# A change to a kernel

A Trainium2 kernel in raw Bass for eight cores. Each change is traced through the code before it is run; then its result is given, and at the end why.

## The inputs

From the reference program:

~~~python
D_MODEL = 2048
BATCH = 8
SEQ = 2048
DEPTH = 2
N_A_LAYERS = DEPTH // 2
N_B_LAYERS = DEPTH - N_A_LAYERS
NH_A = 8
DK_A = D_MODEL // 2 // NH_A
DV_A = D_MODEL // NH_A
QK_A = NH_A * DK_A
V_A = NH_A * DV_A
CONV_A = 4
CHUNK = 64
A_IN_COLS = 2 * QK_A + 3 * V_A + 2 * NH_A
NH_B = 16
DH_B = 128
W_B = NH_B * DH_B
QBLOCK = 128
ALPHA = (2.0 * DEPTH) ** 0.25
BETA = (8.0 * DEPTH) ** -0.25
LN_EPS = 1e-5
kernel_name = "yoco_mlstm_stickbreaking_hybrid"
def setup_inputs(seed: int = 0) -> dict:
    key = jax.random.key(seed)
    ks = jax.random.split(key, 16)
    f32 = jnp.float32
    nrm = lambda k, shape: jax.random.normal(k, shape, f32)
    x = nrm(ks[0], (BATCH, SEQ, D_MODEL))
    a_w_in = nrm(ks[1], (N_A_LAYERS, D_MODEL, A_IN_COLS)) * D_MODEL ** -0.5
    i_bias = 0.1 * nrm(ks[2], (N_A_LAYERS, NH_A))
    f_bias = jnp.linspace(3.0, 6.0, NH_A, dtype=f32)[None, :] + 0.1 * nrm(ks[3], (N_A_LAYERS, NH_A))
    a_gate_b = jnp.concatenate([i_bias, f_bias], axis=-1)
    a_conv_w = nrm(ks[4], (N_A_LAYERS, CONV_A, 2 * QK_A)) * CONV_A ** -0.5
    a_conv_b = 0.01 * nrm(ks[5], (N_A_LAYERS, 2 * QK_A))
    a_head_g = 1.0 + 0.02 * nrm(ks[6], (N_A_LAYERS, V_A))
    a_w_out = nrm(ks[7], (N_A_LAYERS, V_A, D_MODEL)) * (V_A ** -0.5) * BETA
    a_ln_g = 1.0 + 0.02 * nrm(ks[8], (N_A_LAYERS, D_MODEL))
    a_ln_b = 0.02 * nrm(ks[9], (N_A_LAYERS, D_MODEL))
    kv_w = nrm(ks[10], (D_MODEL, 2 * W_B)) * D_MODEL ** -0.5
    b_w_in = nrm(ks[11], (N_B_LAYERS, D_MODEL, 2 * W_B)) * D_MODEL ** -0.5
    b_w_out = nrm(ks[12], (N_B_LAYERS, W_B, D_MODEL)) * (W_B ** -0.5) * BETA
    b_ln_g = 1.0 + 0.02 * nrm(ks[13], (N_B_LAYERS, D_MODEL))
    b_ln_b = 0.02 * nrm(ks[14], (N_B_LAYERS, D_MODEL))
    return {"x": x, "a_w_in": a_w_in, "a_gate_b": a_gate_b, "a_conv_w": a_conv_w, "a_conv_b": a_conv_b,
            "a_head_g": a_head_g, "a_w_out": a_w_out, "a_ln_g": a_ln_g, "a_ln_b": a_ln_b,
            "kv_w": kv_w, "b_w_in": b_w_in, "b_w_out": b_w_out, "b_ln_g": b_ln_g, "b_ln_b": b_ln_b}
~~~

## The kernel

This version passes the check below. Parts that the changes do not touch are left out, as marked.

~~~python
import contextlib
import math
import numpy as np
import concourse.bass as bass
import concourse.mybir as mybir
from concourse.bass_utils import run_bass_kernel_spmd
F32 = mybir.dt.float32
BF16 = mybir.dt.bfloat16
AF = mybir.ActivationFunctionType
ALU = mybir.AluOpType
AX = mybir.AxisListType
S = 2048
D = 2048
KC = 16
NT = 16
NH_A = 8
NH_B = 16
NN = NH_A * NT
# ... lines 19 to 22 left out
K = 1024
SCALE = 128.0 ** -0.5
# ... lines 25 to 31 left out
class Plan:
# ... lines 33 to 48 left out
    def e(self, *a):
        self.ev.append(a)
# ... lines 51 to 56 left out
    def qk_block(self, h, w, tb, first=False):
# ... lines 58 to 66 left out
        self.pend.append(j)
        if tb == 3 and 2 <= h < NH_A - 2:
            self.e("ldqk", h + 2, w)
        yield None
    def flush_silu(self):
        while self.pend:
            j = self.pend.pop(0)
            self.sil.append(j)
            self.e("silu", j)
    def abreast(self, gens):
        for _ in range(4):
            for g in gens:
                next(g)
    def g_tile(self, m, first=False):
        self.gbank.append(self.bank() if first else (1, 7)[m % 2])
        for c in range(0, KC, 4):
            self.e("g", m, c, c + 4)
            if c + 4 < KC:
                yield None
        self.slot[m] = x = min(y for y in range(self.slots) if y not in self.busy)
        self.busy[x] = m
        self.slotof.setdefault(x, []).append(m)
        self.e("gx", m)
        yield None
    def v_tile(self, m, first=False):
        self.vbank.append(self.bank() if first else 2)
        for c in range(0, KC, 8):
            self.e("v", m, c, c + 8)
            if c + 8 < KC:
                yield None
        self.e("vx", m)
        yield None
    def gv_stream(self):
# ... lines 100 to 106 stand in the diff
                    self.e("ldwoa", 2, -1)
    def free_slots(self, low):
        return max((self.slotof[x][-1] for x in self.slotof if x >= low), default=-1) if not any(x >= low for x in self.busy) else None
    def qk_stream(self):
        for h in range(2, NH_A):
            for tb in range(4):
                for w in range(2):
                    yield from self.qk_block(h, w, tb)
        self.e("ldwoa", 3, -1)
    def out_stream(self, X):
        o = self.out[X]
        for t in range(NT):
            self.ldx(X, t)
            self.e("needmid", X, t)
# ... lines 121 to 126 stand in the diff
            self.ldx(X, t + 1)
            for nb in range(4):
                q = 4 * t + nb
                self.ombank[X].append(o["banks"][q % len(o["banks"])])
                for c in range(0, KC, 4):
                    self.e("om", X, q, c, c + 4)
                    if c + 4 < KC:
                        yield None
                was, o["ev"] = o["ev"], q
                if was is not None:
                    self.e("ev", X, was)
                if not o["defer"] or nb == 3:
                    self.e("ev", X, q)
                    o["ev"] = None
                if nb in (1, 2) and o["fin"]:
                    self.finish(X, *o["fin"].pop(0))
                if nb == 2:
                    self.ldx(X, t + 2)
                if nb < 3:
                    yield None
            if X == "A" and self.xtp:
                self.e("xt", self.xtp.pop(0))
            self.e("norm", X, t)
            o["fin"] = [(t, 0), (t, 1)]
            if t == NT - 1:
                for f in o["fin"]:
                    self.finish(X, *f)
            yield None
    def finish(self, X, t, hf):
        i, q = t % 3, self.out[X]["q"]
        self.yst[X][t, hf] = (q, f"{X}y{i}{hf}{q}", self.nth(f"{X}y{i}{hf}{q}"))
        self.e("fin", X, t, hf)
        if X == "A" and hf == 1:
            self.xtp.append(t)
    def ldx(self, X, t):
        o = self.out[X]
        if t >= NT or t <= o["loaded"] or t > o["maxx"]:
# ... lines 164 to 169 left out
    def ld_mid(self, t):
        if t < NT and t > self.midl:
            self.midl = t
            self.e("ldmid", t)
# ... lines 174 to 190 left out
                order = [(0, 0), (0, 1), (0, 2), (1, 0), (1, 1), (1, 2), (0, 3), (1, 3)] + order[8:]
            for k, tb in order:
                j = len(self.pj)
                self.pj.append((h, "KQVZ"[k], tb))
                self.pjbank.append(self.pbank[j % len(self.pbank)])
                for c in range(0, KC, 4):
                    self.e("pj", j, c, c + 4)
                    if c + 4 < KC:
                        yield None
                if tb == 3:
                    self.ldwr(4 * h + k + 4)
                self.e("px", j)
                yield None
                if k == 3 and h == NH_B - 1 and tb < 2:
                    self.e("preload", tb)
                if k == 3 and tb == 3:
                    yield h
    def ldwr(self, u):
        if u < 64:
            self.e("ldwr", u)
    def bpull(self, n):
        for _ in range(n):
            if self.bdone >= NH_B - 1:
                return
            got = next(self.bstream, None)
            if got is not None:
                self.bdone = got
    def build(self):
        e = self.e
        self.out = {X: dict(banks=[1, 2, 3, 7] if X == "A" else [4, 5], ev=None, fin=[], defer=False, loaded=-1,
                            maxx=0 if X == "A" else NT, q="sp") for X in "AB"}
        self.xtp, self.midl = [], -1
        self.gst = {"done": -1, "loaded": 1, "used": -1}
# ... lines 224 to 231 stand in the diff
                e("gif", tb)
                self.flush_silu()
            else:
                e("gif", tb)
                if tb == 3:
                    e("gate1")
                for x, (h, w) in enumerate(heads):
                    for _ in self.qk_block(h, w, tb, True):
                        pass
                    if x:
                        was = self.pend.pop(0)
                        self.sil.append(was)
                        e("silu", was)
                    if tb == 3 and x < 3:
# ... lines 246 to 251 stand in the diff
                e("ldqk", 2, 0)
                e("ldqk", 2, 1)
                e("ldqk", 3, 0)
                e("ldqk", 3, 1)
            tiles = range(4 * tb, 4 * tb + 4)
            if tb == 0:
                self.abreast([self.g_tile(m, True) for m in tiles])
                gens = [self.v_tile(m, True) for m in tiles]
                for _ in range(2):
                    for g in gens:
                        next(g)
            else:
                for m in tiles:
                    for _ in self.g_tile(m, True):
                        pass
                    if m == 13:
                        e("gate5")
# ... lines 269 to 274 stand in the diff
        for i in range(2):
            e("ktr", i)
        e("sc", 0)
        e("kp", 0)
        given = 0
        for n in range(NN + 1):
            want = min(672, (516 * (n + 1)) // 100 if n < 100 else 516 + 6 * (n - 99)) - given
            given += want
            def fill(x):
                for _ in range(x):
                    next(gvs, None)
            if n + 1 < NN:
                e("sc", n + 1)
            if given < 672 or want:
                fill(want // 2)
            else:
                self.opfill("A", 1)
            if n + 1 < NN:
                e("kp", n + 1)
            if n < NN:
                e("st", n)
            if n >= 1:
                e("ob", n - 1)
            if given < 672 or want:
                fill(want - want // 2)
            else:
                self.opfill("A", 4 if n < NN else 3)
            if n >= 1:
                e("oc", n - 1)
            if n < NN:
                e("oa", n)
                del self.busy[self.slot[n]]
            self.flush_silu()
            if n >= 4:
                next(qks, None)
                next(qks, None)
            if n >= NN - 2 and n < NN:
# ... lines 312 to 320 stand in the diff
                    e("ldwoa", nb, self.free_slots(low))
                    self.slots = low
                    del woa[nb]
            if n == 120:
                self.ld_mid(0)
                self.ldx("A", 0)
            if n == 125:
                e("ldln", "A")
        assert not woa and given == 672
        self.bdone, self.bstream = -1, self.proj_stream()
        self.pbank = [4, 5, 1, 2, 3, 6]
        self.out["A"]["banks"] = [1, 2, 3, 7, 6, 4, 5]
        self.out["A"]["maxx"] = NT
        self.ldwr(0)
        self.ldwr(1)
        self.pull("A", 100000)
        self.ldwr(2)
        self.ldwr(3)
        self.bpull(24)
        e("xt", self.xtp.pop(0))
        self.bpull(8)
        self.pbank = [4, 5, 6]
        e("crossinit")
        while self.bdone < 0:
            self.bpull(1)
        last = False
        oB = self.out["B"]
        oB["defer"], oB["q"] = True, "pool"
        for k in range(NUN + 2):
            quota = 0
            if k < NUN:
                h = UNITS[k][0]
                while self.bdone < h:
# ... lines 354 to 370 left out
            elif last:
# ... lines 372 to 420 left out
        oB["defer"], oB["q"] = False, "sp"
# ... lines 422 to 428 left out
silu ACT has a q/k block in QT or KT
# ... lines 430 to 438 left out
gm POOL has an o/z tile's product times the head norm's scale
hg DVE has halved the scale of a head's norm
sc PE has a chunk's scores
stm DVE has a chunk's weighted scores
kp ACT has a chunk's weighted keys
num PE has a chunk's numerators
st PE has a chunk's state update
c32 DVE has the new state
cb ACT has the new state in bf16
oa DVE steps of a chunk's head norm, six each
rs POOL has a chunk's root
mk ACT has a chunk's mixed tile
pj PE has a cross projection block in its bank
pk ACT has moved a K, Q or V block
# ... lines 453 to 476 left out
        self.eng, self.sem, self.seen = eng, sem, {}
    def wait_ge(self, name, v):
        if v > self.seen.get(name, 0):
            self.seen[name] = v
            self.eng.wait_ge(self.sem(name), v)
def build():
# ... lines 483 to 489 left out
    a_g = dt_in("a_g", [NH_A, 128, KC, 512])
    a_v = dt_in("a_v", [NH_A, 128, KC, 256])
# ... lines 492 to 502 left out
    mid_a = nc.dram_tensor("mid_a", [NT, 128, D], BF16).ap()
    mid_b = nc.dram_tensor("mid_b", [4, 128, KC, 512], BF16).ap()
    plan = Plan()
    with contextlib.ExitStack() as es:
# ... lines 507 to 510 left out
        def sem(name):
            if name not in sems:
                sems[name] = es.enter_context(nc.semaphore("s_" + name))
            return sems[name]
        for line in SEMS.split("\n"):
            if line:
                sem(line.split()[0])
        def mv(lo, cols, dt=BF16):
            nb = cols * (2 if dt == BF16 else 4)
            ap = M[:, lo // 2:(lo + nb) // 2]
            return ap if dt == BF16 else ap.bitcast(dt)
        class Bump:
            def __init__(self, lo, hi):
                self.p, self.hi = lo, hi
            def __call__(self, cols, dt=BF16):
                lo = self.p
                self.p += (cols * (2 if dt == BF16 else 4) + 31) // 32 * 32
                assert self.p <= self.hi, (self.p, self.hi)
                return mv(lo, cols, dt)
        def w16(lo, cols):
            return mv(lo, KC * cols).rearrange("p (c n) -> p c n", c=KC)
        al = Bump(205 * K + 640, 207 * K)
        IDB = al(128)
        MASKC = al(128, F32)
        STATS = [al(24, F32) for i in range(2)]
        MV = [al(2, F32) for i in range(2)]
        LS = [al(4, F32) for i in range(2)]
        NH = al(1, F32)
        XTv = mv(0, 4 * KC * 512).rearrange("p (b c j) -> p b c j", b=4, c=KC)
        WAG = [w16((64 + 24 * i) * K, 512) for i in range(2)]
        WAV = [w16((80 + 24 * i) * K, 256) for i in range(2)]
        WQK = [w16((112 + 4 * i) * K, 128) for i in range(4)]
        QT = mv(160 * K, 8 * 512).rearrange("p (b j) -> p b j", b=8)
        KT = mv(168 * K, 8 * 512).rearrange("p (b j) -> p b j", b=8)
        al = Bump(176 * K, 205 * K + 640)
        UB = [al(515, F32) for i in range(2)]
        ACC = [al(512, F32) for i in range(2)]
        VX = [al(VW) for i in range(4)] + [mv(160 * K - 1600 * (i + 1), VW) for i in range(15)]
# ... lines 549 to 556 stand in the diff
        STM = [al(128) for i in range(2)]
        KP = [al(128) for i in range(2)]
        WW = al(128, F32)
        FL = al(128, F32)
        DB = al(128, F32)
        PRT = al(80, F32)
        HALO = al(12, F32).rearrange("p (s k) -> p s k", s=4)
        Z3 = al(4, F32)
        BST = [al(6, F32) for i in range(2)]
        BMV = [al(2, F32) for i in range(2)]
        SS = [al(8, F32) for i in range(2)]
        al = Bump(128 * K, 160 * K - 15 * 1600)
        WGI = al(KC * 16).rearrange("p (c n) -> p c n", c=KC)
        ID32 = al(128, F32)
        ONE32 = al(128, F32)
        GB = al(16, F32)
        GI = al(128, F32)
        SPF = al(128, F32)
        BP = al(128, F32)
        AA = al(128, F32)
        TMP = al(128, F32)
        SMX = al(2, F32)
        ROW = al(512, F32)[0:1, :].rearrange("p (a b) -> p a b", a=4)
        SCN = al(3 * 136, F32)[0:1, :]
        SD0, SD1, SR2 = (SCN[:, 136 * i:136 * (i + 1)] for i in range(3))
# ... lines 582 to 588 stand in the diff
        VVs = [mv(144 * K + 4 * K * i, S).rearrange("p (t n) -> p t n", t=NT) for i in range(2)]
        VT = mv(152 * K, S)
        MS = [mv(156 * K + K * i, 512) for i in range(3)]
        SZ = [mv(80 * K + 2 * K * i, 512, F32) for i in range(NSZ)]
        al = Bump(176 * K, 205 * K + 640)
        U = [al(514, F32) for i in range(NU)]
        P = [al(514, F32) for i in range(NP)]
        A = [al(512) for i in range(6)] + [mv((106 + i) * K, 512) for i in range(4)]
        atl = [(al.p + 31) // 32 * 32, 160 * K, 164 * K]
        AT = [mv(lo, 2048).rearrange("p (j q) -> p j q", j=4) for lo in atl]
        al.p = atl[0] + 4 * K
        ZM = al(514)
        ZZ = al(2)
        WOBL = [64, 68, 72, 76, 90, 94, 98, 102, 120, 124, 144, 152, 112, 116, 168, 172]
        WOB = [mv(lo * K, 4 * 512).rearrange("p (c n) -> p c n", c=4) for lo in WOBL]
        MIDG = [w16(16 * i * K, 512) for i in range(2)]
        SCR = {"A": [[mv(lo, D // 2, F32) for lo in los] for los in
                     ((176 * K, 180 * K), (160 * K, 164 * K), (184 * K + 512, 188 * K + 512))],
               "B": [[mv(lo * K, D // 2, F32) for lo in los] for los in ((48, 52), (56, 60), (128, 136))]}
        LNG = {"A": mv(88 * K, D, F32), "B": mv(32 * K, D, F32)}
        LNB = {"A": mv(96 * K, D, F32), "B": mv(40 * K, D, F32)}
        XB = [mv((104 + 4 * i) * K, D) for i in range(2)]
        def sts(n):
            return n + 1 - (n + 1) // NT
        def kqv(j):
            return sum(kind != "Z" for _, kind, _ in plan.pj[:j + 1])
        def ms_before(z):
            return z // 3 - (z == 63)
        pjord = {p: j for j, p in enumerate(plan.pj)}
        kqvs = [kqv(j) for j in range(len(plan.pj))]
        zs_ = [j + 1 - kqvs[j] for j in range(len(plan.pj))]
        def before(m):
            x = plan.slotof[plan.slot[m]]
# ... lines 622 to 624 left out
        def blk(n):
            h, t = n // NT, n % NT
            return h, t, (4 * h + t // 4) % 8, slice((t % 4) * 128, (t % 4 + 1) * 128), t * 8 + h
        def tensor():
            pe, P_ = Engine(nc.tensor, sem), nc.tensor
            held = {}
            def take(bank, kind, x):
# ... lines 632 to 635 left out
                elif was == "ca":
                    pe.wait_ge("ca", y)
                elif was == "g":
                    pe.wait_ge("ge", y + 1)
                elif was == "v":
                    pe.wait_ge("ve", y + 1)
                elif was == "sc":
                    pe.wait_ge("stm", y + 1)
                elif was == "num":
                    pe.wait_ge("oa", 6 * y + 5)
                elif was == "st":
                    pe.wait_ge("c32", sts(y))
                elif was in ("omA", "omB"):
                    pe.wait_ge(was[2] + "ev", 2 * y + 1)
                elif was == "pj":
# ... lines 651 to 654 left out
                elif was == "fz":
                    pe.wait_ge("us", y + 1)
                elif was == "mix":
                    pe.wait_ge("mx", y + 1)
                elif was == "tp":
# ... lines 660 to 662 left out
            def qk(j, lo, hi):
# ... lines 664 to 666 left out
                if lo == 0:
# ... lines 668 to 670 left out
                for c in range(lo, hi):
# ... lines 672 to 704 left out
            def g(m, lo, hi):
                h, t = m // NT, m % NT
                bank = plan.gbank[m]
                if lo == 0:
# ... lines 709 to 711 left out
                for c in range(lo, hi):
# ... lines 713 to 718 left out
            def v(m, lo, hi):
                h, t = m // NT, m % NT
                bank = plan.vbank[m]
                if lo == 0:
                    take(bank, "v", m)
                    if h:
                        pe.wait_ge(f"d_wav{h % 2}", 16 * ((h + 1) // 2))
                for c in range(lo, hi):
                    if h == 0:
                        pe.wait_ge(f"d_v0{c // 8}", 16)
                    mm = P_.matmul(PS[bank][:, 0:256], lhsT=XTv[:, t // 4, c, (t % 4) * 128:(t % 4 + 1) * 128],
                                   rhs=WAV[h % 2][:, c, :], start=(c == 0), stop=(c == KC - 1))
                if hi == KC:
                    mm.then_inc(sem("vp"), 1)
            def sc(n):
                h, t, b, sl, col = blk(n)
                take(0, "sc", n)
                for w in range(2):
                    pe.wait_ge("silu", silord[plan.qkord[h, w, t // 4]] + 1)
                P_.matmul(PS[0][:, 0:128], lhsT=KT[:, b, sl], rhs=QT[:, b, sl], start=True, stop=True).then_inc(sem("sc"), 1)
            def st(n):
                h, t, b, sl, col = blk(n)
                nb = 4 + n % 2
                take(nb, "num", n)
                pe.wait_ge("stm", n + 1)
                pe.wait_ge("ve", n + 1)
                pe.wait_ge("iv", 2)
                mm = P_.matmul(PS[nb][:, 0:257], lhsT=STM[n % 2], rhs=VX[plan.slot[n]], start=True, stop=(t == 0))
                if t > 0:
                    pe.wait_ge("cb", sts(n - 1))
                    mm = P_.matmul(PS[nb][:, 0:257], lhsT=QT[:, b, sl], rhs=CB, start=False, stop=True)
                mm.then_inc(sem("num"), 1)
                if t < NT - 1:
                    take(6, "st", n)
                    pe.wait_ge("kp", n + 1)
                    P_.matmul(PS[6][:, 0:257], lhsT=KP[n % 2], rhs=VX[plan.slot[n]], start=True, stop=True).then_inc(sem("st"), 1)
            def om(X, q, lo, hi):
                t, nb = q // 4, q % 4
                bank = plan.ombank[X][q]
# ... lines 758 to 764 stand in the diff
                        pe.wait_ge("mx", 60 + t // 4 + 1)
                    else:
# ... lines 767 to 773 stand in the diff
                            pe.wait_ge("d_wob2", 32)
                        if nb == 3:
                            pe.wait_ge("d_wob3", 64)
                        lhsT = MIDG[t // 4 % 2][:, c, (t % 4) * 128:(t % 4 + 1) * 128]
                        rhs = WOB[4 * nb + c // 4][:, c % 4, :]
                    mm = P_.matmul(PS[bank][:, :], lhsT=lhsT, rhs=rhs, start=(c == 0), stop=(c == KC - 1))
                if hi == KC:
                    mm.then_inc(sem(X + "om"), 1)
            def pj(j, lo, hi):
                h, kind, tb = plan.pj[j]
                u = 4 * h + "KQVZ".index(kind)
                bank = plan.pjbank[j]
                if lo == 0:
                    take(bank, "pj", j)
                    pe.wait_ge(f"d_wr{u % 4}", 16 * (u // 4 + 1))
                    for p in range(2):
                        pe.wait_ge(f"d_x1t{p}", 16 * (2 * tb + 2))
                for c in range(lo, hi):
                    mm = P_.matmul(PS[bank][:, :], lhsT=WR[u % 4][:, c, :], rhs=XTv[:, tb, c, :],
                                   start=(c == 0), stop=(c == KC - 1))
                if hi == KC:
                    mm.then_inc(sem("pj"), 1)
            def fz(k, i):
                h, gq, sb = UNITS[k]
                n, w = 4 * k + i, width(k, i)
                take(n % 3, "fz", n)
                pe.wait_ge("pk", kqvs[pjord[h, "Q", gq]])
                pe.wait_ge("pk", kqvs[pjord[h, "K", sb]])
                t0 = gq * 512 + i * 128
                P_.matmul(PS[n % 3][:, 0:w], lhsT=QTs[h % 2][:, t0:t0 + 128],
                          rhs=KTs[h % 2][:, sb * 512:sb * 512 + w], start=True, stop=True).then_inc(sem("zf"), 1)
            tbuf = [PT, PS[6][:, :].bitcast(BF16)]
            def tp(k, pr):
# ... lines 807 to 834 left out
            own = dict(qk=qk, gif=gif, gate2=gate2, gate3=gate3, gate4=gate4, gate5=gate5, g=g, v=v, sc=sc,
                       st=st, om=om, pj=pj, fz=fz, tp=tp, av=av)
# ... lines 837 to 839 left out
        def scalar():
            ac, A_ = Engine(nc.scalar, sem), nc.scalar
            def qkx(j):
# ... lines 843 to 845 left out
                if tb == 0:
                    ac.wait_ge("iv", 5)
                    A_.copy(out=UB[u][:, 0:3], in_=Z3[:, 0:3]).then_inc(sem("u"), 1)
                else:
                    ac.wait_ge("u", ucum[plan.qkord[h, w, tb - 1] + 1])
                    A_.copy(out=UB[u][:, 0:3], in_=HALO[:, hl, :]).then_inc(sem("u"), 1)
                ac.wait_ge("qk", j + 1)
                A_.copy(out=UB[u][:, 3:515], in_=PS[bank][:, :]).then_inc(sem("u"), 1)
                if tb < 3:
                    ac.wait_ge("u", ucum[j] + 1)
                    A_.copy(out=HALO[:, hl, :], in_=PS[bank][:, 509:512]).then_inc(sem("u"), 1)
            def silu(j):
                h, w, tb = plan.qk[j]
                b = (4 * h + tb) % 8
                ac.wait_ge("acc", 4 * (j + 1))
                if h >= 2:
                    ac.wait_ge("num", NT * (h - 2) + 4 * tb + 4)
                A_.activation(out=(QT, KT)[w][:, b, :], in_=ACC[j % 2], func=AF.Silu).then_inc(sem("silu"), 1)
            def gate1():
                ac.wait_ge("cv", 1)
                A_.activation(out=TMP, in_=SPF, func=AF.Exp, scale=-1.0).then_inc(sem("ca"), 1)
                ac.wait_ge("ca", 1)
                A_.activation(out=SPF, in_=TMP, func=AF.Ln, bias=1.0, scale=1.0).then_inc(sem("ca"), 1)
            def gate5():
                ac.wait_ge("cv", 12)
                A_.activation(out=WW, in_=TMP, func=AF.Exp, bias=-0.5 * math.log(128.0), scale=1.0).then_inc(sem("ca"), 1)
                ac.wait_ge("cv", 13)
                A_.activation(out=FL, in_=BP, func=AF.Exp).then_inc(sem("ca"), 1)
                A_.activation(out=DB, in_=PS[7][:, 128:256], func=AF.Exp).then_inc(sem("ca"), 1)
            def gx(m):
                p, x = m % 2, plan.slot[m]
                ac.wait_ge("g", m + 1)
                ac.wait_ge("gt", m - 1)
                ac.wait_ge("oa", 6 * before(m) + 6)
                A_.activation(out=GT[x], in_=PS[plan.gbank[m]][:, 0:256], func=AF.Tanh, scale=0.5)
                A_.activation(out=GZ[p], in_=PS[plan.gbank[m]][:, 256:512], func=AF.Silu).then_inc(sem("ge"), 1)
            def vx(m):
                x, y = plan.slot[m], before(m)
                ac.wait_ge("vp", m + 1)
                if y >= 0 and y % NT < NT - 1:
                    ac.wait_ge("st", sts(y))
                elif y >= 0:
                    ac.wait_ge("num", y + 1)
                A_.copy(out=VX[x][:, 0:256], in_=PS[plan.vbank[m]][:, 0:256]).then_inc(sem("ve"), 1)
# ... lines 890 to 900 stand in the diff
                    ac.wait_ge("c32", sts(n))
                    ac.wait_ge("num", n + 1)
                    ac.wait_ge("ca", 5)
                    A_.activation(out=CB, in_=C32, func=AF.Copy, scale=DB[:, col + 8:col + 9]).then_inc(sem("cb"), 1)
# ... lines 905 to 912 stand in the diff
                for hf in range(2):
                    seg = SCR[X][t % 3][hf]
                    A_.activation(out=seg, in_=seg, func=AF.Identity, bias=LS[p][:, 3:4],
                                  scale=LS[p][:, 1:2]).then_inc(sem(X + "xn"), 1)
            def fin(X, t, hf):
                if X == "A":
                    ac.wait_ge("Afin", 2 * (2 * t + hf) + 2)
                    ac.wait_ge(f"d_x1t{t % 2}", 16 * (t // 2))
                    if t == 0:
                        ac.wait_ge("vp", NN)
                    A_.copy(out=XB[t % 2][:, hf * 1024:(hf + 1) * 1024], in_=SCR[X][t % 3][hf]).then_inc(sem("Axb"), 1)
            def px(j):
                h, kind, tb = plan.pj[j]
                bank = plan.pjbank[j]
                bsl = slice(tb * 512, (tb + 1) * 512)
                ac.wait_ge("pj", j + 1)
                if kind == "Z":
                    z = 4 * h + tb
                    ac.wait_ge("mx", z - NSZ + 1)
                    if z < NSZ:
                        ac.wait_ge("Aom", 64)
                    A_.activation(out=SZ[z % NSZ], in_=PS[bank][:, :], func=AF.Sigmoid).then_inc(sem("sg"), 1)
                elif kind == "V":
                    ac.wait_ge(f"d_vt{tb}", 16 * h)
                    ac.wait_ge("Aom", 64)
                    A_.copy(out=VT[:, bsl], in_=PS[bank][:, :]).then_inc(sem("pk"), 1)
                else:
                    ac.wait_ge("Aom", 64)
                    ac.wait_ge("zf", 40 * (h - 1))
                    A_.copy(out=(KTs if kind == "K" else QTs)[h % 2][:, bsl], in_=PS[bank][:, :]).then_inc(sem("pk"), 1)
            def fz(k, i):
                n, w = 4 * k + i, width(k, i)
                ac.wait_ge("zf", n + 1)
                ac.wait_ge("sn", n - NU + 1)
                A_.activation(out=U[n % NU][:, 512 - w:512], in_=PS[n % 3][:, 0:w], func=AF.Sigmoid,
                              scale=-SCALE).then_inc(sem("us"), 1)
            tbuf = [PT, PS[6][:, :].bitcast(BF16)]
            def tp(k, pr):
# ... lines 951 to 953 left out
                for jj in range(2):
                    j = 2 * pr + jj
                    f0 = j * 128 if sb == gq else 0
                    cp = A_.copy(out=AT[k % NAT][:, j, f0:512], in_=tbuf[pr][:, jj * 512 + f0:(jj + 1) * 512])
# ... lines 958 to 960 left out
            own = dict(qkx=qkx, silu=silu, gate1=gate1, gate5=gate5, gx=gx, vx=vx, kp=kp, st=st, ob=ob, norm=norm,
# ... lines 962 to 965 left out
        def vector():
# ... lines 967 to 977 left out
            def hgs(h):
# ... lines 979 to 994 left out
            def gate1():
# ... lines 996 to 998 left out
                V.tensor_tensor(out=SPF.rearrange("p (t h) -> p t h", h=8), in0=g3[:, :, 8:16],
                                in1=GB[:, 8:16].unsqueeze(1).broadcast_to([128, NT, 8]), op=ALU.add).then_inc(sem("cv"), 1)
                V.tensor_tensor(out=GI.rearrange("p (t h) -> p t h", h=8), in0=g3[:, :, 0:8],
                                in1=GB[:, 0:8].unsqueeze(1).broadcast_to([128, NT, 8]), op=ALU.add).then_inc(sem("cv"), 1)
# ... lines 1003 to 1036 left out
            def sc(n):
                h, t, b, sl, col = blk(n)
                ve.wait_ge("sc", n + 1)
                ve.wait_ge("ca", 3)
                ve.wait_ge("num", n - 1)
                V.scalar_tensor_tensor(out=STM[n % 2], in0=PS[0][:, 0:128], scalar=WW[:, col:col + 1],
                                       in1=MASKC, op0=ALU.mult, op1=ALU.mult).then_inc(sem("stm"), 1)
            def st(n):
                h, t, b, sl, col = blk(n)
                if t == NT - 1:
                    return
                ve.wait_ge("st", sts(n))
                ve.wait_ge("cb", sts(n) - 1)
                if t == 0:
                    V.tensor_copy(out=C32, in_=PS[6][:, 0:257]).then_inc(sem("c32"), 1)
                else:
                    ve.wait_ge("ca", 5)
                    ve.wait_ge("c32", sts(n) - 1)
                    V.scalar_tensor_tensor(out=C32, in0=C32, scalar=DB[:, col:col + 1], in1=PS[6][:, 0:257],
                                           op0=ALU.mult, op1=ALU.add).then_inc(sem("c32"), 1)
            def oa(n):
                h, t, b, sl, col = blk(n)
                p, nb = n % 2, 4 + n % 2
                ss = lambda i: SS[p][:, i:i + 1]
                ve.wait_ge("num", n + 1)
                V.bn_stats(out=BST[p], in_=PS[nb][:, 0:256]).then_inc(sem("oa"), 1)
                ve.wait_ge("cv", 14)
                V.tensor_scalar(out=ss(4), in0=PS[nb][:, 256:257], scalar1=-1.0, scalar2=FL[:, col:col + 1],
                                op0=ALU.mult, op1=ALU.max).then_inc(sem("oa"), 1)
                ve.wait_ge("oa", 6 * n + 2)
                V.tensor_scalar(out=ss(0), in0=PS[nb][:, 256:257], scalar1=ss(4), scalar2=RT_EPS,
                                op0=ALU.max, op1=ALU.mult).then_inc(sem("oa"), 1)
                V.bn_aggr(out=BMV[p], in_=BST[p]).then_inc(sem("oa"), 1)
                ve.wait_ge("oa", 6 * n + 4)
                ve.wait_ge("mk", n - 1)
                ve.wait_ge("gm", n + 1)
                V.scalar_tensor_tensor(out=HB[p], in0=PS[nb][:, 0:256], scalar=BMV[p][:, 0:1], in1=GT[plan.slot[n]],
                                       op0=ALU.subtract, op1=ALU.mult).then_inc(sem("oa"), 1)
                V.scalar_tensor_tensor(out=ss(1), in0=ss(0), scalar=ss(0), in1=BMV[p][:, 1:2],
                                       op0=ALU.mult, op1=ALU.add).then_inc(sem("oa"), 1)
            def ev(X, q):
                t, nb = q // 4, q % 4
                seg = SCR[X][t % 3][nb // 2][:, (nb % 2) * 512:(nb % 2 + 1) * 512]
                ve.wait_ge(X + "om", q + 1)
                _, slot, v = plan.xld[X][t, nb // 2]
# ... lines 1082 to 1085 left out
                V.bn_stats(out=STATS[t % 2][:, nb * 6:(nb + 1) * 6], in_=seg).then_inc(sem(X + "ev"), 1)
# ... lines 1087 to 1113 left out
            def crossinit():
                for q in range(NT):
# ... lines 1116 to 1125 left out
            rev = lambda ap, lo, hi: ap[:, lo:hi][:, ::-1]
# ... lines 1127 to 1167 left out
            own = dict(hgs=hgs, qkx=qkx, gate1=gate1, gate2=gate2, gate3=gate3, gate4=gate4, gate5=gate5, gx=gx, sc=sc, st=st,
                       oa=oa, ev=ev, norm=norm, fin=fin, px=px, crossinit=crossinit, sn=sn, sb=sb, mix=mix)
# ... lines 1170 to 1172 left out
        def load_x(q, X, t):
            for hf in range(2):
# ... lines 1175 to 1186 left out
                elif t == 0:
                    q.wait_ge("silu", 64)
                elif t <= 2:
                    q.wait_ge("num", NN)
                    q.wait_ge("oa", 6 * NN)
                    q.wait_ge("gt", NN)
                    q.wait_ge("st", sts(NN - 1))
# ... lines 1194 to 1201 left out
        def gpsimd():
# ... lines 1203 to 1215 left out
            def ldg(h):
                if h >= 2:
                    po.wait_ge("g", NT * (h - 1))
                G.dma_start(out=WAG[h % 2], in_=a_g[h]).then_inc(sem(f"d_wag{h % 2}"), 16)
                if h >= 2:
                    po.wait_ge("vp", NT * (h - 1))
                G.dma_start(out=WAV[h % 2], in_=a_v[h]).then_inc(sem(f"d_wav{h % 2}"), 16)
            WQ0 = mv(112 * K, 4 * KC * 128).rearrange("p (s n) -> p s n", s=4)
# ... lines 1224 to 1247 left out
            po.wait_ge("d_xt1", 80)
            ldg(1)
            def gx(m):
                h, x = m // NT, plan.slot[m]
# ... lines 1252 to 1254 left out
            def oa(n):
                p = n % 2
                po.wait_ge("iv", 3)
                po.wait_ge("oa", 6 * n + 6)
                G.tensor_tensor(out=SS[p][:, 2:3], in0=SS[p][:, 1:2], in1=NH, op=ALU.pow).then_inc(sem("rs"), 1)
            def ldwoa(nb, n):
                if nb == 0:
# ... lines 1262 to 1264 left out
                if nb < 2:
                    po.wait_ge("oa", 6 * n + 6)
                    po.wait_ge("num", n + 1)
                    po.wait_ge("st", sts(n))
                elif nb == 3:
                    po.wait_ge("qk", 64)
                elif nb == 2:
                    po.wait_ge("g", 112)
                G.dma_start(out=WOA[nb], in_=a_wo[nb]).then_inc(sem(f"d_woa{nb}"), 16)
# ... lines 1274 to 1277 left out
            def ldwr(u):
                if u < 4:
                    po.wait_ge("kp", NN)
                    po.wait_ge("num", NN)
                    if u >= 2:
                        po.wait_ge("Aom", 64)
# ... lines 1284 to 1286 left out
            def ldwob(i, after):
                nb, q = i // 4, i % 4
                if after >= 0:
                    po.wait_ge("sb", after + 1)
                po.wait_ge("Aom", 64)
                po.wait_ge("Aev", 128)
                if i in (10, 11):
                    po.wait_ge("av", 2 * LASTU)
                    po.wait_ge("pj", len(plan.pj))
                    for tb in range(4):
                        po.wait_ge(f"d_vt{tb}", 256)
                elif i >= 12:
                    po.wait_ge("pj", len(plan.pj))
                elif 4 <= i < 8:
                    for t in range(13, 16):
                        _, yslot, yv = plan.yst["A"][t, 1]
                        po.wait_ge("d_" + yslot, yv)
                    for p in range(2):
                        po.wait_ge(f"d_x1t{p}", 128)
                G.dma_start(out=WOB[i], in_=b_wo[nb][:, q * 4:(q + 1) * 4, :]).then_inc(sem(f"d_wob{0 if i < 10 else nb}"), 16)
            def ldx(X, t):
                if plan.xld[X][t, 0][0] == "pool":
                    load_x(po, X, t)
            def fin(X, t, hf):
                if plan.yst[X][t, hf][0] == "pool":
                    store_y(po, X, t, hf)
            own = dict(gx=gx, oa=oa, ldg=ldg, ldqk=ldqk, ldwoa=ldwoa, norm=norm, ldwr=ldwr, ldwob=ldwob, ldx=ldx, fin=fin)
            for name, *a in plan.ev:
                if name in own:
                    own[name](*a)
        def sync():
            sp, Q = Engine(nc.sync, sem), nc.sync
            Q.dma_start(out=PRT, in_=a_par).then_inc(sem("d_par"), 16)
            Q.dma_start(out=GB, in_=a_gate_b.partition_broadcast(128)).then_inc(sem("d_par"), 16)
# ... lines 1321 to 1343 stand in the diff
            def ldln(X):
                if X == "A":
                    sp.wait_ge("g", NN)
                else:
                    sp.wait_ge("pj", len(plan.pj))
                Q.dma_start(out=LNG[X], in_=(a_ln_g if X == "A" else b_ln_g).partition_broadcast(128)).then_inc(sem(f"d_{X}ln"), 16)
                Q.dma_start(out=LNB[X], in_=(a_ln_b if X == "A" else b_ln_b).partition_broadcast(128)).then_inc(sem(f"d_{X}ln"), 16)
            def fin(X, t, hf):
                if plan.yst[X][t, hf][0] == "sp":
                    store_y(sp, X, t, hf)
            def xt(t):
                sp.wait_ge("Axb", 2 * t + 2)
                sp.wait_ge("g", NN)
                sp.wait_ge("vp", NN)
                sp.wait_ge("qk", 64)
                Q.dma_start_transpose(out=XTv[:, t // 4, :, (t % 4) * 128:(t % 4 + 1) * 128], in_=XB[t % 2]).then_inc(sem(f"d_x1t{t % 2}"), 16)
            def px(j):
                h, kind, tb = plan.pj[j]
                if kind == "V":
                    sp.wait_ge("pk", kqvs[j])
                    if h >= 2:
                        sp.wait_ge("av", 20 * (h - 1))
                    Q.dma_start_transpose(out=VVs[h % 2][:, 4 * tb:4 * tb + 4, :], in_=VT[:, tb * 512:(tb + 1) * 512]).then_inc(sem(f"d_vt{tb}"), 16)
            def sb(k, i):
                n, w = 4 * k + i, width(k, i)
                if k >= LASTU:
                    return
                sp.wait_ge("sb", n + 1)
                sp.wait_ge("av", 2 * (k - NAT) + 2)
                Q.dma_start_transpose(out=AT[k % NAT][:, 0:w // 128, i * 128:(i + 1) * 128], in_=A[n % NA][:, 0:w]).then_inc(sem(f"d_tr{n % NA}"), 16)
            def mix(k):
                h, gq, sb_ = UNITS[k]
                z = 4 * h + gq
                if h == NH_B - 1 and gq < 2:
                    return
                sp.wait_ge("mx", z + 1)
                Q.dma_start(out=mid_b[gq][:, h, :], in_=MS[z % 3]).then_inc(sem(f"d_ms{z % 3}"), 16)
            def stored(g, hs):
                for h in hs:
                    z = 4 * h + g
                    sp.wait_ge(f"d_ms{z % 3}", 16 * (ms_before(z) + 1))
            def preload(g):
                sp.wait_ge("pj", len(plan.pj))
                stored(g, range(NH_B - 1))
                Q.dma_start(out=MIDG[g][:, 0:15, :], in_=mid_b[g][:, 0:15, :]).then_inc(sem(f"d_midg{g}"), 16)
            def midg(g):
                sp.wait_ge("Bom", 16 * (g - 1))
                stored(g, range(NH_B))
                Q.dma_start(out=MIDG[g % 2], in_=mid_b[g]).then_inc(sem(f"d_midg{g % 2}"), 16)
            own = dict(ldhg=ldhg, ktr=ktr, oc=oc, ldmid=ldmid, ldx=ldx, ldln=ldln, fin=fin, xt=xt, px=px, sb=sb, mix=mix, preload=preload, midg=midg)
# ... lines 1394 to 1396 left out
            for X in "AB":
                for t in range(NT):
                    for hf in range(2):
                        _, slot, v = plan.yst[X][t, hf]
                        sp.wait_ge("d_" + slot, v)
# ... lines 1402 to 1415 left out
def kernel(**inputs):
# ... lines 1417 to 1419 left out
    og = wi[:, 4096:6144].reshape(D, NH_A, 1, 256)
    zg = wi[:, 6144:8192].reshape(D, NH_A, 1, 256)
# ... lines 1422 to 1452 left out
~~~

## The check

Each version is built for the chip and then run in the instruction-level simulator with its race detector on. The run must end, and the outputs must be finite and agree with the reference within bounds. A version can fail by a data race, a semaphore race, a deadlock, NaN or inf, wrong values, a read of memory that it has not written, or a refusal by the build. The simulator fills memory that was never written with NaN and refuses most reads of bytes that still belong to an earlier tile.

## Change 1, to the kernel above

~~~diff
--- before.py
+++ after.py
@@ -100,7 +100,11 @@
         for m in range(NT, NN):
             yield from self.g_tile(m)
             yield from self.v_tile(m)
+            if m % NT == 5 and 3 <= m // NT + 1 < NH_A:
+                self.e("hgs", m // NT + 1)
             if m % NT == NT - 1:
+                if m // NT + 2 < NH_A:
+                    self.e("ldhg", m // NT + 2)
                 if m // NT + 2 < NH_A:
                     self.e("ldg", m // NT + 2)
                 if m // NT == 6:
@@ -121,6 +125,7 @@
             if X == "A":
                 self.ld_mid(t)
                 self.ld_mid(t + 1)
+                self.ld_mid(t + 2)
             elif t % 4 == 0:
                 self.gst["used"] = t // 4 - 1
                 self.try_load()
@@ -224,8 +229,6 @@
         self.live = {X: self.out_stream(X) for X in "AB"}
         self.left = {"A": 15, "B": 0}
         heads = [(h, w) for h in range(2) for w in range(2)]
-        e("ldhg", 0)
-        e("ldhg", 1)
         for tb in range(4):
             if tb < 2:
                 self.abreast([self.qk_block(h, w, tb, True) for h, w in heads])
@@ -246,6 +249,9 @@
                         e(("gate2", "gate3", "gate4")[x])
                 self.flush_silu()
             if tb == 0:
+                e("ldhg", 0)
+                e("ldhg", 1)
+            if tb == 1:
                 e("hgs", 0)
                 e("hgs", 1)
             if tb == 3:
@@ -269,6 +275,8 @@
                     for _ in self.v_tile(m, True):
                         pass
         e("ldg", 2)
+        e("ldhg", 2)
+        e("hgs", 2)
         qks, gvs = self.qk_stream(), self.gv_stream()
         ktr = 0
         woa = {0: (14, 30), 1: (4, 92)}
@@ -312,9 +320,6 @@
                 self.opfill("A", 1)
             if n % 4 == 3 and (n + 5) // 4 < 32:
                 e("ktr", (n + 5) // 4)
-            if n % NT == NT - 1 and n // NT + 2 < NH_A:
-                e("ldhg", n // NT + 2)
-                e("hgs", n // NT + 2)
             for nb in list(woa):
                 low, start = woa[nb]
                 if n >= start and self.free_slots(low) is not None:
@@ -549,8 +554,8 @@
         GT = [al(256, F32) for i in range(4)] + [mv(160 * K - 1600 * (i + 1) + 544, 256, F32) for i in range(15)]
         GZ = [al(256, F32) for i in range(2)]
         HB = [al(256, F32) for i in range(2)]
-        MK = [al(256) for i in range(2)]
-        KN = [al(512).rearrange("p (t d) -> p t d", t=4) for i in range(3)]
+        MK = [al(256) for i in range(4)]
+        KN = [al(512).rearrange("p (t d) -> p t d", t=4) for i in range(2)]
         HGR = [al(256, F32) for i in range(2)]
         C32 = al(VW, F32)
         CB = al(VW)
@@ -582,7 +587,7 @@
         hv = lambda ap: ap.rearrange("p (h t) -> p h t", h=8)
         th = lambda ap: ap.rearrange("p (t h) -> p h t", h=8)
         WOA = [w16(lo * K, 512) for lo in (128, 144, 64, 112)]
-        MIDL = [w16((80 + 4 * i) * K, 128) for i in range(2)]
+        MIDL = [w16(lo * K, 128) for lo in (80, 84, 194)]
         WR = [w16(lo * K, 128) for lo in (168, 172, 112, 116)]
         QTs = [mv(128 * K + 4 * K * i, S) for i in range(2)]
         KTs = [mv(136 * K + 4 * K * i, S) for i in range(2)]
@@ -758,7 +763,7 @@
                 if lo == 0:
                     take(bank, "om" + X, q)
                     if X == "A":
-                        pe.wait_ge(f"d_midl{t % 2}", 16 * (t // 2 + 1))
+                        pe.wait_ge(f"d_midl{t % 3}", 16 * (t // 3 + 1))
                         pe.wait_ge(f"d_woa{nb}", 16)
                     elif t < 8:
                         pe.wait_ge(f"d_midg{t // 4}", 16)
@@ -767,7 +772,7 @@
                         pe.wait_ge(f"d_midg{t // 4 % 2}", 32)
                 for c in range(lo, hi):
                     if X == "A":
-                        lhsT, rhs = MIDL[t % 2][:, c, :], WOA[nb][:, c, :]
+                        lhsT, rhs = MIDL[t % 3][:, c, :], WOA[nb][:, c, :]
                     else:
                         pe.wait_ge("d_wob0", 160)
                         if nb == 2 and c >= 8:
@@ -890,11 +895,11 @@
             def kp(n):
                 h, t, b, sl, col = blk(n)
                 i = n // 4
-                ac.wait_ge(f"d_kn{i % 3}", 16 * (i // 3 + 1))
+                ac.wait_ge(f"d_kn{i % 2}", 16 * (i // 2 + 1))
                 ac.wait_ge("ca", 3)
                 if n >= 2:
                     ac.wait_ge("st", sts(n - 2))
-                A_.activation(out=KP[n % 2], in_=KN[i % 3][:, n % 4, :], func=AF.Copy, scale=WW[:, col:col + 1]).then_inc(sem("kp"), 1)
+                A_.activation(out=KP[n % 2], in_=KN[i % 2][:, n % 4, :], func=AF.Copy, scale=WW[:, col:col + 1]).then_inc(sem("kp"), 1)
             def st(n):
                 h, t, b, sl, col = blk(n)
                 if t < NT - 1:
@@ -905,8 +910,8 @@
             def ob(n):
                 p = n % 2
                 ac.wait_ge("rs", n + 1)
-                ac.wait_ge(f"d_mk{p}", 16 * (n // 2))
-                A_.activation(out=MK[p], in_=HB[p], func=AF.Copy, scale=SS[p][:, 2:3]).then_inc(sem("mk"), 1)
+                ac.wait_ge(f"d_mk{n % 4}", 16 * (n // 4))
+                A_.activation(out=MK[n % 4], in_=HB[p], func=AF.Copy, scale=SS[p][:, 2:3]).then_inc(sem("mk"), 1)
             def norm(X, t):
                 p = t % 2
                 ac.wait_ge(X + "nm", 3 * t + 3)
@@ -1321,23 +1326,31 @@
             def ldhg(h):
                 if h >= 2:
                     sp.wait_ge("gm", NT * (h - 1))
+                else:
+                    sp.wait_ge("d_xt1", 32)
                 Q.dma_start(out=HGR[h % 2], in_=a_hg[:, h * 256:(h + 1) * 256].partition_broadcast(128)).then_inc(sem(f"d_hg{h % 2}"), 16)
             def ktr(i):
                 h, tb = i // 4, i % 4
                 sp.wait_ge("silu", silord[plan.qkord[h, 1, tb]] + 1)
-                sp.wait_ge("kp", 4 * (i - 3) + 4)
-                Q.dma_start_transpose(out=KN[i % 3], in_=KT[:, i % 8, :]).then_inc(sem(f"d_kn{i % 3}"), 16)
+                sp.wait_ge("kp", 4 * (i - 2) + 4)
+                Q.dma_start_transpose(out=KN[i % 2], in_=KT[:, i % 8, :]).then_inc(sem(f"d_kn{i % 2}"), 16)
             def oc(n):
-                h, t, p = n // NT, n % NT, n % 2
+                h, t, p = n // NT, n % NT, n % 4
                 sp.wait_ge("mk", n + 1)
                 Q.dma_start(out=mid_a[t][:, h * 256:(h + 1) * 256], in_=MK[p]).then_inc(sem(f"d_mk{p}"), 16)
             def ldmid(t):
                 sp.wait_ge("vp", 112)
-                if t >= 2:
-                    sp.wait_ge("Aom", 4 * (t - 1))
+                if t == 2:
+                    sp.wait_ge("num", NN)
+                    sp.wait_ge("oa", 6 * NN)
+                    sp.wait_ge("st", sts(NN - 1))
+                    for p in range(4):
+                        sp.wait_ge(f"d_mk{p}", 4 * NN)
+                elif t >= 3:
+                    sp.wait_ge("Aom", 4 * (t - 2))
                 n = NT * (NH_A - 1) + t
-                sp.wait_ge(f"d_mk{n % 2}", 16 * (n // 2 + 1))
-                Q.dma_start_transpose(out=MIDL[t % 2], in_=mid_a[t]).then_inc(sem(f"d_midl{t % 2}"), 16)
+                sp.wait_ge(f"d_mk{n % 4}", 16 * (n // 4 + 1))
+                Q.dma_start_transpose(out=MIDL[t % 3], in_=mid_a[t]).then_inc(sem(f"d_midl{t % 3}"), 16)
             def ldx(X, t):
                 if plan.xld[X][t, 0][0] == "sp":
                     load_x(sp, X, t)
~~~

### Trace

1. Inventory of the diff, in order.
 - `gv_stream`: `hgs` h+1 at m%16==5 (h+1 ≥ 3), `ldhg` h+2 at m%16==15.
 - `out_stream`: for A, an extra `self.ld_mid(t + 2)`.
 - `build` of the plan: `ldhg` 0/1 move to tb 0, `hgs` 0/1 to tb 1, `ldhg`/`hgs` 2 go before the chunk loop, and the per-head pair in that loop is removed.
 - Buffers: MK 2→4, KN 3→2; MIDL 2→3, the third at 194 K.
 - PE `om`: semaphore and index `t % 3`.
 - ACT `kp`: `i % 2`. ACT `ob`: `MK[n % 4]`, `d_mk{n % 4}`.
 - SP: `ldhg` gains a wait on `d_xt1`; `ktr`, `oc`, `ldmid` are re-indexed; `ldmid(2)` gains waits on num, oa, st and all four `d_mk`.

2. Moved head norm loads. `ldhg(3)` is emitted at m=31 and waits for gm ≥ 32; `hgs(3)` comes at m=37, after it. `ldhg(2)` stands before the loop and waits for gm ≥ 16, which tiles 0 to 15, already planned, supply. The removed loop lines carried no waits of their own, and SP's waits live in `ldhg`. The body of `hgs` and the writer of `d_xt1` are left out, so nothing more can be settled here.

3. Space. MK grows by 2 × 512 = 1024 bytes and KN shrinks by 512 × 2 = 1024, so everything after KN keeps its place. The total is unchanged.

4. KN with two slots. `ktr(i)` waits `kp ≥ 4*(i - 2) + 4`, the last reader of block i−2. First trips: `ktr(0)` and `ktr(1)` need nothing. `ktr(2)`, emitted at n=3, needs kp 4, and `kp(3)` was emitted at n=2. `ktr(31)`, at n=119, needs kp 120, and `kp(119)` was emitted at n=118. `kp(4i)` waits `16 * (i // 2 + 1)`: for i=2, 32, which is the second DMA on `d_kn0`. The slot is refilled only after its readers, so counts cannot mix.

5. MK with four slots. `ob(n)` waits `d_mk{n % 4} ≥ 16*(n // 4)`: n=3 gives 0, n=4 gives 16 from `oc(0)`, n=127 gives 496 from `oc(123)`. `oc(n)` waits mk n+1, so it reads finished data. HB stays at two slots, and `oa` waits `mk ≥ n - 1`, which covers reader n−2. This closes.

6. `ldmid(t)` reads `mid_a[t]`, written by chunks 16h+t. All have the same n%4 because 16 is a multiple of 4. With n=112+t, the wait `16 * (n // 4 + 1)` counts every one of them on one semaphore. MK slot reuse keeps chunk n+4 from adding early. For t=0: 464, through `oc(112)`.

7. MIDL[2] spans 194 K to 198 K. Offsets from 176 K, with VW between 257 and 272 by the 1600-byte slots: UB ends at 4160, ACC 8256, VX 10432, GT 14528, GZ 16576, HB 18624, MK 20672, KN 22720. MIDL[2] is 18432 to 22528. It covers the last 192 bytes of HB[1], all of MK, and most of KN. SCR A ends at 192 K + 512, clear of it. So the first write must follow the last chunk's HB, MK and KN uses, and the new waits ask for exactly that: `d_mk{p} ≥ 4 * NN` = 512 means 32 stores on each slot, through `oc(127)`. Does anything let `kp(127)` slip past? ACT runs it before `ob(127)`, and the Trainium skill's PSUM page states that the ScalarE queue is strict FIFO. The memory order looks intended and sound.

8. The remaining question is where `ldmid(2)` sits in SP's program, because SP also issues every `oc`: both are in `own=dict(ldhg=ldhg, ktr=ktr, oc=oc, ldmid=ldmid, ...)`. The out stream for A starts through `opfill` in the chunk loop. `want` is `min(672, ... 516 + 6 * (n - 99)) - given`. At n=124 given becomes 666; at n=125 it becomes 672. At n=126 want is 0, so `if given < 672 or want` fails and `self.opfill("A", 1)` runs before the chunk's `ob` and `oc`.

9. That first step of `out_stream("A")` enters t=0 and runs `self.ld_mid(0)`, `self.ld_mid(1)` and the new `self.ld_mid(2)`. `ld_mid` only tests `t < NT and t > self.midl`, so `("ldmid", 2)` is appended at n=126. Is there a holdback like the one for x loads? `ldx` tests `t > o["maxx"]`, and maxx is 0 for A until after the loop; `ld_mid` has no such test.

10. Events after that point: `ob(125)` and `oc(125)` later in n=126, `oc(126)` at n=127, `oc(127)` at n=128. SP reaches `ldmid(2)` and waits. num 128, oa 768 and st can still be met by other engines: `ob(126)` needs only `oc(122)`, and `ob(127)` only `oc(123)`. Then `d_mk0 ≥ 512` is met, its last store being `oc(124)` from n=125. `d_mk1 ≥ 512` needs `oc(125)`, which stands behind this wait on the same SP stream. It can never be issued. `d_mk2` and `d_mk3` have the same defect.

11. Could the left-out `opfill`/`pull` postpone the stream? `self.left = {"A": 15, "B": 0}` gives A a 15-step budget before the drain `pull("A", 100000)`, and the calls at n=126 to 128 are where it is spent. A single step before the last `oc` suffices. The later re-sorting of events, if any, is left out.
 In the former code `ldmid(2)` came at t=1 with only an Aom wait and one slot's store count, so SP never waited there for a store behind it.

12. PE `om` for t=2 uses `d_midl2 ≥ 16`, and t=5 needs 32, consistent with `t // 3 + 1`. `ldmid(t ≥ 3)` waits `Aom ≥ 4*(t - 2)`, the readers of tile t−3. These are sound, but for t ≥ 2 never reached.

13. Weighing: no memory race was found in the printed lines. The SP self-wait of steps 8 to 10 is the same on every schedule: SP stops at `ldmid(2)` with `d_mk1` at 496 and the run is expected to hang. The one doubt is the unseen body of `opfill`.

Verdict before the run: it deadlocks (chance of passing: 6 in 100).

### Result

The version deadlocked.

~~~text
DeadlockException: Deadlock detected!
simulate(): machine quiescent with 5 timeline(s) still parked — deadlock:
  Core 0: SP waits for an instruction of its own.
  Core 0: SP is stuck at I-1305 (EventSemaphore, just before kernel.py:1353): s_d_mk1 (Sem210) is 496 and must be >= 512. SP I-1310 (DMACopy, kernel.py:1340) would add 16, but comes 5 instructions after this wait, on the same engine.
  Core 0: DVE is stuck at I-6336 (EventSemaphore, just before kernel.py:1088): s_d_Ax10sp (Sem219) is 0 and must be >= 16. SP I-1316 (DMACopy, kernel.py:1199) would add 16, but comes 11 instructions after I-1305, where SP is stuck; 4 more instructions would add to it.
  Core 0: PE is stuck at I-23730 (EventSemaphore, just before kernel.py:784): s_d_midl2 (Sem218) is 0 and must be >= 16. SP I-1308 (DmaTransposeAnt, kernel.py:1353) would add 16, but comes 3 instructions after I-1305, where SP is stuck; 4 more instructions would add to it.
  Core 0: ACT is stuck at I-13879 (EventSemaphore, just before kernel.py:928): s_Afin (Sem145) is 0 and must be >= 2. DVE I-6346 (TensorTensor, kernel.py:1109) would add 1, but comes 10 instructions after I-6336, where DVE is stuck; 63 more instructions would add to it.
  Core 0: PL is stuck at I-675 (EventSemaphore, just before kernel.py:1282): s_Anm (Sem142) is 3 and must be >= 5. DVE I-6363 (BNStatsAggregate, kernel.py:1096) would add 1, but comes 27 instructions after I-6336, where DVE is stuck; 44 more instructions would add to it.
~~~

## Why change 1 failed

Another version passed the same check. Against the failing version:

~~~diff
--- before.py
+++ after.py
@@ -125,7 +125,8 @@
             if X == "A":
                 self.ld_mid(t)
                 self.ld_mid(t + 1)
-                self.ld_mid(t + 2)
+                if t:
+                    self.ld_mid(t + 2)
             elif t % 4 == 0:
                 self.gst["used"] = t // 4 - 1
                 self.try_load()
~~~

SP runs its events in plan order. The new `self.ld_mid(t + 2)` runs in the first step of `out_stream("A")`, at t=0. `given` reaches 672 at n=125, so `self.opfill("A", 1)` at n=126 appends `ldmid` 2 before that trip's `e("oc", n - 1)`. `ldmid(2)` asks all four `d_mk` for `4 * NN` = 512, that is 32 stores per slot. `d_mk0` has its last from `oc(124)`. `d_mk1` has 31 stores, 496; the 32nd is `oc(125)`, which the same engine issues after the wait. This agrees with I-1305 and I-1310, five instructions apart. PE, DVE, ACT and PL park behind SP.

The repair's `if t:` leaves `ldmid` 2 to t=1. A tile of the stream takes 16 steps and `self.left` gives A 15, so t=1 comes in the drain, after `oc(127)`. The wait stays and still guards `MIDL[2]` over HB, MK and KN, so the repair cures the fault; that 15 is a hard cap is likely, since `opfill` is not printed.

The rule comes from code and message: an engine cannot wait for its own later instruction. A chip would hang too (not run): the Trainium skill's DMA page has waits happen on the issuing sequencer before dispatch.

The trace in hindsight. The forecast was right, and for the right cause. Steps 8 to 10 decided it: `ldmid` 2 appended at n=126, `oc(125)` behind it on SP, `d_mk1` at 496 against 512, all as the message prints.

Step 11 is false in "with only an Aom wait and one slot's store count": the former `ldmid(2)` also waited for `vp` 112. Nothing rested on it. Step 12 is false in "for t ≥ 2 never reached" as far as PE goes: the message has PE parked at the `d_midl2` wait of `om` for t=2, so it reached that wait and never passed it. The offsets in step 7 (18432 to 22528, 192 bytes of HB[1]) and the counts in steps 4 to 6 recount correctly.

Steps 2 and 11 touched left-out lines (`hgs`, the `d_xt1` writer, `opfill`). The result settles that the stream takes a step before the last `oc`; the passing version shows the moved head norm loads and the two KN slots clear the check.

To carry over. When a prefetch is moved earlier in an engine's event order and given waits for the final counts of a semaphore, list the instructions that raise that semaphore and check that none is issued by the same engine after the wait, taking the emission trip by trip near the loop's end.
